# A change to a kernel

A Trainium2 kernel in raw Bass. Each change is traced through the code before it is run; then its result is given, and at the end why.

## The inputs

From the reference program:

~~~python
D_MODEL = 1024
BATCH = 1
SEQ = 256
DEPTH = 1
GRID_W = 64
CTX_LEN = 256
HEAD_DIM = 64
A_HEADS = 4
A_KV_HEADS = 2
A_WIDTH = A_HEADS * HEAD_DIM
A_KV_WIDTH = A_KV_HEADS * HEAD_DIM
HY_WIDTH = 256
HY_ORDER = 2
HY_IN = (HY_ORDER + 1) * HY_WIDTH
HY_BANDS = 16
HY_EMB_DIM = 1 + 2 * HY_BANDS
HY_HIDDEN = 64
HY_FILTER_CH = 2 * HY_ORDER * HY_WIDTH
HY_FAST_DECAY = 0.3
HY_SLOW_DECAY = 1.5
HY_TARGET = 1e-2
D_HEADS = 4
D_VALUE_DIM = 2 * HEAD_DIM
D_WIDTH = D_HEADS * D_VALUE_DIM
D_QK_WIDTH = D_HEADS * 2 * HEAD_DIM
MIX_WIDTH = A_WIDTH + HY_WIDTH + D_WIDTH
IN_SPLITS = (A_WIDTH, A_WIDTH + A_KV_WIDTH, A_WIDTH + 2 * A_KV_WIDTH, A_WIDTH + 2 * A_KV_WIDTH + HY_IN, A_WIDTH + 2 * A_KV_WIDTH + HY_IN + D_QK_WIDTH, A_WIDTH + 2 * A_KV_WIDTH + HY_IN + 2 * D_QK_WIDTH)
IN_WIDTH = A_WIDTH + 2 * A_KV_WIDTH + HY_IN + 2 * D_QK_WIDTH + D_WIDTH
D_FF = 2816
ROPE_THETA = 10000.0
Q_BLOCK = 128
EPS = 1e-6
DEPTH_2 = 2
HEAD_DIM_2 = D_MODEL // 16
SB_HEADS = 6
def setup_inputs(seed=0):
    out = dict(first_inputs(seed))
    for name, value in second_inputs(seed + 1).items():
        if name != "x":
            out[name + "_2"] = value
    return out
def setup_inputs(seed=0):
    import zlib
    import numpy as np
    out = dict(_drawn_inputs(seed))
    spreads = {}
    factors = {'norm1_g': 7.772,
     'norm2_g': 6.061,
     'qn_a': 8.0,
     'kn_a': 8.0,
     'qn_d': 8.0,
     'kn_d': 8.0,
     'lam_q1': 7.451,
     'lam_k1': 8.0,
     'lam_q2': 7.361,
     'lam_k2': 8.0,
     'hy_conv_b': 4.648,
     'hy_fb3': 5.408,
     'hy_freq': 8.0,
     'g_out': 6.52,
     'ffn_conv_b': 8.0,
     'sb_qn_g_2': 8.0,
     'sb_kn_g_2': 8.0,
     'ml_conv_b_2': 4.542,
     'ml_i_b_2': 64.0,
     'sg_vn_g_2': 64.0,
     'sg_b_2': 64.0,
     'out_g_2': 14.049,
     'norm2_g_2': 28.017}
    for name, (base, spread) in spreads.items():
        noise = np.random.default_rng([zlib.crc32(name.encode()), seed]).standard_normal(out[name].shape)
        drawn = base * np.exp(spread * noise) if base else spread * noise
        out[name] = jnp.asarray(drawn.astype(out[name].dtype))
    for name, factor in factors.items():
        out[name] = (out[name] * factor).astype(out[name].dtype)
    return out
~~~

## The kernel

This version passes the check below. Parts that the changes do not touch are left out, as marked.

~~~python
import math
from contextlib import ExitStack
import numpy as np
import concourse.bass as bass
from concourse import mybir
ALU = mybir.AluOpType
ACT = mybir.ActivationFunctionType
F32 = mybir.dt.float32
U32 = mybir.dt.uint32
AX = mybir.AxisListType
P = 128
D = 1024
KC = D // P
T = 256
TB = T // P
HD = 64
# ... lines 17 to 19 left out
X_COLS = A_COLS + 128 + 512
# ... lines 21 to 23 left out
IN_TILES = [(0, 384), (384, 384), (768, 512), (1280, 512), (1792, 256)]
# ... lines 25 to 29 left out
LAYERS = 2
# ... lines 31 to 33 left out
Z_COLS = 2444
# ... lines 35 to 41 left out
WSLOTS = 3
WSIZE = 4096
# ... lines 44 to 56 left out
MAIN = WSLOTS * WSIZE + 4096
# ... lines 58 to 63 left out
def gated_before(m):
    slots = PAIRS_U - 2 - FIRST_GATED
    return min(GBATCHES, max(0, -(-(m - FIRST_GATED) * GBATCHES // slots)))
# ... lines 67 to 79 stand in the diff
C1 = {}
_at = 0
for _name, _n in [("bmod", 48), ("n1g", 8), ("n2g", 8), ("hcw", 18), ("hcb", 6), ("gout", 8),
# ... lines 83 to 88 left out
for _name, _n in [("n1g", 8), ("n2g", 8), ("mcw", 24), ("mcb", 6), ("outg", 8), ("qg", 1), ("kg", 1),
# ... lines 90 to 93 left out
class Jobs:
    def __init__(self, full, free):
        self.full, self.free = full, free
        self.placed = [{} for _ in range(LAYERS + 1)]
# ... lines 98 to 104 left out
    def wait_full(self, eng, name):
        bank, n = self.where[name]
        eng.wait_ge(self.full[bank], n + 1)
    def wait_read(self, eng, name):
        bank, n = self.where[name]
        eng.wait_ge(self.free[bank], n + 1)
class Steps:
    def __init__(self, eng, sem):
        self.eng, self.sem, self.n = eng, sem, 0
    def __call__(self, ins):
        self.wait(self.later(ins))
    def later(self, ins):
        self.n += 1
        ins.then_inc(self.sem, 1)
# ... lines 119 to 121 left out
def build(nc, ins, out):
    ctx = ExitStack()
    with ctx:
# ... lines 125 to 131 left out
        jobs = Jobs(psum_full, psum_free)
        XT = sb("XT", [P, KC, T])
        HT = sb("HT", [P, KC, T])
        arena = sb("arena", [P, ARENA])
        WR = arena[:, 0:WSLOTS * WSIZE].rearrange("p (n c) -> p n c", n=WSLOTS)
        SQF = arena[:, WSLOTS * WSIZE:MAIN]
# ... lines 138 to 151 left out
        rstd = sb("rstd", [P, 2, T])
# ... lines 153 to 207 left out
        AC = view(cc_at + 4096, 2, 512)
# ... lines 209 to 211 left out
        CP2 = take(C2_COLS)
        wa_at = a_at[0]
        Z = take(TB, Z_COLS)
# ... lines 215 to 240 left out
        GR = [SQF[:, n * D:(n + 1) * D] for n in range(4)] + [take(D) for _ in range(RING - 4)]
# ... lines 242 to 246 left out
        RC = small[:, 80:82]
# ... lines 248 to 250 left out
        S1 = {n: sem(n) for n in (
            "consts_in", "x_in", "ctx_in", "silu_exp", "y_done", "filters_in", "windows_in", "rows_in", "params_in", "gain_in",
            "silu_c_ready", "x_squared", "ctx_squared", "sq_rooted", "normed", "h_ready", "sine_in",
            "sine_out", "filter_abs", "filter_norm", "lam_dots", "lam_exps", "heads_squared", "heads_mean",
            "heads_rooted", "heads_ready", "score_max", "probs_mixed", "yf_ready", "y_squared", "y_mean",
# ... lines 256 to 262 stand in the diff
            "onehot", "g_stored", "w_first", "acts_in", "v_used", "row_acts", "yp_ready",
            "yp_used", "x_done", "rows_used")
        S2 = {n: sem(n) for n in LAYER_NAMES}
# ... lines 266 to 268 left out
        def s(name):
            return S1[name] if name in S1 else S2[name]
        def since(name):
            return now[0] * COUNTS.get(name, 0)
# ... lines 273 to 275 left out
        def begin_layer(layer):
            now[0] = layer
            jobs.stage(layer + 1)
        ctx.enter_context(nc.allow_non_contiguous_dma("layouts"))
        block = ctx.enter_context(nc.Block())
        loads, first_tile = [], []
# ... lines 282 to 289 left out
        def mod_rows(t):
            return SQF[:, 3072 + (t % 2) * 512:3584 + (t % 2) * 512] if t >= MODS_BEFORE_ATTENTION else \
# ... lines 292 to 306 left out
        def _(pe):
# ... lines 308 to 322 left out
            def weights(src, width):
                n = len(loads)
                if callable(src):
                    src = src(now[0])
                tile = {"src": src, "width": width, "n": n, "last": None}
# ... lines 328 to 334 left out
            def square_sums(name, slot, ready=None):
                ps = begin(name)
                for k in range(KC):
                    if ready and k % 2 == 0:
                        pe.wait_ge(ready[0], ready[1] + k // 2 + 1)
                    last = mm(ps[:, 0:T], ONES, SQ[:, slot, k, :], k == 0, k == KC - 1)
                end(last, name)
# ... lines 342 to 362 left out
            def token_job(name, w, lhs, b, c0, width, ready=None, banks=range(8)):
                ps = begin(name, banks)
                for k in range(KC):
                    if ready:
                        pe.wait_ge(ready[0], ready[1] + k + 1)
                    last = mm(ps[:, 0:width], lhs[:, k, b * P:(b + 1) * P], w[:, k, c0:c0 + width],
                              k == 0, k == KC - 1)
                end(last, name)
            def transposes(name, parts, rows=P, banks=range(8)):
                ps = begin(name, banks)
                for j, part in enumerate(parts):
                    last = pe.transpose(ps[0:rows, j * P:(j + 1) * P], part, IDENT)
                end(last, name)
# ... lines 376 to 455 left out
            for t in range(2):
                c0 = X_COLS + 384 * t
# ... lines 458 to 499 left out
            def values(i):
                kind, b, h = ITEMS[i]
                jobs.wait_read(pe, f"pt{i}")
                c, width = ((h // 2) * HD, HD) if kind == "A" else (128 + h * P, P)
# ... lines 504 to 585 left out
            def up(f):
                tile, w = weights(ins["w_up"][f], WSIZE)
                w = w.rearrange("p (k n) -> p k n", k=KC)
                channel_job(f"fa{f}", w, HT, [0, P], range(4), (s("h_ready"), KC + 1) if f == 0 else None)
                used_up.append(tile)
                channel_job(f"fv{f}", w, HT, [2 * P, 3 * P], range(4))
            def down(f):
                tile, w = weights(ins["w_down"][f], 2 * D)
# ... lines 594 to 610 left out
            down(FC // 2 - 1)
            jobs.wait_full(pe, "down3")
            for layer in range(LAYERS):
# ... lines 614 to 620 stand in the diff
                    w = w.rearrange("p (k n) -> p k n", k=KC)
                    for b in range(TB):
# ... lines 623 to 631 stand in the diff
                    for j in range(3):
# ... lines 633 to 638 stand in the diff
                mm(ps[:, 0:MLH], LE, LF[:, 0, :], True, True)
                mm(ps[:, MLH:2 * MLH], ONES, LF[:, 0, :], True, False)
                end(mm(ps[:, MLH:2 * MLH], LE, LF[:, 1, :], False, True), "bc")
                token_tile(0)
# ... lines 643 to 647 left out
                token_tile(1)
# ... lines 649 to 669 left out
                def sb_exponents(h):
                    pe.wait_ge(s("sb_spm"), since("sb_spm") + h + 1)
# ... lines 672 to 676 left out
                def sb_values(h):
                    pe.wait_ge(s("sb_w"), since("sb_w") + h + 1)
# ... lines 679 to 692 left out
                def scores_between():
                    pe.wait_ge(s("sbk_ready"), since("sbk_ready") + 1)
# ... lines 695 to 738 left out
                for g in range(4):
# ... lines 740 to 743 left out
                    open_job(f"lo{g}", g, out_tiles[g // 2][1], HT, [g % 2 * 256, g % 2 * 256 + P], range(4, KC))
                for g in (0, 1):
                    jobs.wait_read(pe, f"y2t{g}")
                for g in range(4):
                    if g % 2 == 1:
                        used_up.append(out_tiles[g // 2][0])
                    close_job(f"lo{g}", out_tiles[g // 2][1], HT, [g % 2 * 256, g % 2 * 256 + P], range(4))
                square_sums("ls2", 0, (s("l_squared"), since("l_squared") + 4))
                pe.wait_ge(s("keys_in"), since("keys_in") + 16)
                def sub_scores(t, b):
# ... lines 754 to 757 left out
                        last = mm(ps[:, j * NK:(j + 1) * NK], QP[:, 4 * t + j, b * P:(b + 1) * P],
                                  KEYS[:, (4 * t + j) * NK:(4 * t + j + 1) * NK], True, True)
# ... lines 760 to 767 stand in the diff
                        if j == 1:
                            used_up.append(tile)
                        channel_job(f"pq{2 * t + j}", w, XG, [j * 256, j * 256 + P],
                                    ready=(s("x_weighted"), since("x_weighted")) if t == 0 and j == 0 else None)
                        if t:
# ... lines 773 to 779 stand in the diff
                    for a in range(2):
                        if a == 1:
                            used_up.append(tile)
                        ps = begin(f"u{2 * q + a}", LOWER)
                        for x in range(2):
                            c = (2 * a + x) * P
                            for k in range(KC):
                                last = mm(ps[:, x * TD:(x + 1) * TD], w[:, k, c:c + P], HT[:, k, 0:TD],
# ... lines 788 to 806 left out
                def expert_values(q):
                    tile, w = weights(lambda layer: ins["peer_v_2"].rearrange("l e d -> (l e) d")[
# ... lines 809 to 818 left out
                    tile["last"] = (s("v_used"), since("v_used") + q + 1)
# ... lines 820 to 849 left out
        def _(act):
# ... lines 851 to 856 left out
            def copy_out(name, dst, src):
                jobs.wait_full(act, name)
                act.activation(dst, src, ACT.Copy).then_inc(psum_free[jobs.where[name][0]], 1)
            def bank(name):
                return psum[jobs.where[name][0]]
            def free(name):
                return psum_free[jobs.where[name][0]]
            act.wait_ge(s("params_in"), 32)
            act.activation(CE[:, :, :], CS[:, :, :], ACT.Exp, scale=-1.0).then_inc(s("silu_exp"), 1)
            def modulation_row(t):
# ... lines 867 to 869 left out
                act.activation(mod_rows(t), bank(f"modr{t}")[:, :], ACT.Copy).then_inc(free(f"modr{t}"), 1)
# ... lines 871 to 884 left out
            act.activation(SQ[:, 0, :, :], XT[:, :, :], ACT.Square).then_inc(s("x_squared"), 1)
            modulation_row(3)
            act.wait_ge(s("consts_in"), 16)
            root("sq_rooted", rstd[:, 0, :], lambda: jobs.wait_read(act, "ssx"))
# ... lines 889 to 891 left out
            root("sq_rooted", rstd[:, 1, :], lambda: jobs.wait_read(act, "ssc"))
# ... lines 893 to 932 left out
            for g in range(3):
                jobs.wait_full(act, f"ut{g}")
                act.activation(U[:, :, g * 256:(g + 1) * 256],
                               bank(f"ut{g}")[:, :].rearrange("p (b c) -> p b c", b=TB),
                               ACT.Copy).then_inc(free(f"ut{g}"), 1)
# ... lines 938 to 967 left out
            def scaled_out(name, dst, g, col):
                jobs.wait_full(act, name)
                for j in range(2):
                    last = act.activation(dst[:, 2 * g + j, :], bank(name)[:, j * T:(j + 1) * T], ACT.Copy,
                                          scale=col(2 * g + j))
                last.then_inc(free(name), 1)
            for g in (0, 1):
                scaled_out(f"yt{g}", HT, g, lambda c: CP[:, C1["gout"] + c:C1["gout"] + c + 1])
# ... lines 976 to 979 left out
            for g in (2, 3):
                scaled_out(f"yt{g}", HT, g, lambda c: CP[:, C1["gout"] + c:C1["gout"] + c + 1])
            for g in range(4):
                jobs.wait_read(act, f"wo{g}")
                act.activation(SQ[:, 0, 2 * g:2 * g + 2, :], XT[:, 2 * g:2 * g + 2, :], ACT.Square
                               ).then_inc(s("x_squared"), 1)
            root("sq_rooted", rstd[:, 0, :], lambda: jobs.wait_read(act, "ss2"))
            shifted(2, HT, 24)
# ... lines 988 to 992 left out
            for layer in range(LAYERS):
                for g in range(4):
                    jobs.wait_read(act, f"y{g}" if layer else f"down{g}")
                begin_layer(layer)
                def squares(g):
                    act.activation(SQ[:, 0, 2 * g:2 * g + 2, :], XT[:, 2 * g:2 * g + 2, :], ACT.Square
                                   ).then_inc(s("l_squared"), 1)
# ... lines 1000 to 1009 stand in the diff
                steps(act.activation(GA[:, 6:8, 0:MLH], GA[:, 6:8, 0:MLH], ACT.Exp, scale=-1.0))
                act.activation(GA[:, 6:8, 0:MLH], GA[:, 6:8, 0:MLH], ACT.Ln, bias=1.0).then_inc(s("gate_ln"), 1)
                jobs.wait_read(act, "z41")
                act.activation(Z[:, :, MLO0:MLO0 + 384], Z[:, :, MLO0:MLO0 + 384], ACT.Exp,
                               scale=-1.0).then_inc(s("o_exp"), 1)
                act.wait_ge(s("ml_conv"), since("ml_conv") + 1)
                act.activation(SQF[:, 0:1536], MQ.rearrange("p c t -> p (c t)"), ACT.Exp,
                               scale=-1.0).then_inc(s("ml_exp"), 1)
# ... lines 1018 to 1020 left out
                steps(act.activation(Z[:, :, SG0:SG0 + 512], Z[:, :, SG0:SG0 + 512], ACT.Gelu_apprx_tanh))
                act.activation(SQF[:, 3072:3584].rearrange("p (b c) -> p b c", b=TB),
                               Z[:, :, SG0 + 256:SG0 + 512], ACT.Square).then_inc(s("sg_squared"), 1)
# ... lines 1024 to 1027 left out
                act.activation(SQF[:, 1536:3072].rearrange("p (b c) -> p b c", b=TB), Z[:, :, 0:768],
                               ACT.Square).then_inc(s("sbk_squared"), 1)
                root("sbk_rooted", small[:, 0:32], lambda: act.wait_ge(s("sbk_mean"), since("sbk_mean") + 1))
                act.wait_ge(s("ml_d"), since("ml_d") + 1)
                act.activation(ML_W[:, :, :], ML_W[:, :, :], ACT.Exp, scale=-1.0).then_inc(s("ml_w"), 1)
                jobs.wait_read(act, "mt")
                act.activation(GA[:, 12:14, 0:MLH], GA[:, 10:12, 0:MLH], ACT.Exp,
                               scale=-1.0).then_inc(s("expm"), 1)
                z_out(3, [0])
                act.wait_ge(s("layer_params_in"), since("layer_params_in") + 32)
                for g in range(3):
                    name = f"sqk{g}"
                    jobs.wait_full(act, name)
                    for j in range(2):
                        c = C2["qg"] if 2 * g + j < 3 else C2["kg"]
                        last = act.activation(QK2[:, 2 * g + j, :], bank(name)[:, j * T:(j + 1) * T], ACT.Copy,
                                              scale=CP2[:, c:c + 1])
                    last.then_inc(free(name), 1)
                z_out(3, [1])
                for h in range(SBH):
                    jobs.wait_full(act, f"sz{h}")
                    last = steps.later(act.activation(SB_W[:, h, :], bank(f"sz{h}")[:, 0:384], ACT.Abs))
                    if h % 3 == 2:
                        steps.wait(last)
                        done = steps.later(act.activation(SB_W[:, h - 2:h + 1, :], SB_W[:, h - 2:h + 1, :],
                                                          ACT.Exp, scale=-1.0))
                steps.wait(done)
                for h in range(0, SBH, 2):
                    act.activation(SB_W[:, h:h + 2, :], SB_W[:, h:h + 2, :], ACT.Ln, bias=1.0
                                   ).then_inc(s("sb_exp"), 1)
                y2_squares = SQF[:, 0:2048].rearrange("p (b c) -> p b c", b=TB)
                act.wait_ge(s("y2_done"), since("y2_done") + 1)
# ... lines 1060 to 1062 left out
                for h in range(SBH):
                    jobs.wait_read(act, f"se{h}")
                    act.activation(SB_W[:, h, :], SB_W[:, h, :], ACT.Exp).then_inc(s("sb_wexp"), 1)
# ... lines 1066 to 1068 left out
                for h in range(SBH):
                    copy_out(f"so{h}", Y2[:, :, h * HD:(h + 1) * HD],
# ... lines 1071 to 1074 left out
                for g in (2, 3):
                    scaled_out(f"y2t{g}", HT, g, lambda c: CP2[:, C2["outg"] + c:C2["outg"] + c + 1])
                act.wait_ge(s("y2_mean"), since("y2_mean") + 2)
                act.activation(y2_stats[:, :, 0:SBH], y2_stats[:, :, 0:SBH], ACT.Sqrt).then_inc(s("y2_rooted"), 1)
                for g in (0, 1):
                    scaled_out(f"y2t{g}", HT, g, lambda c: CP2[:, C2["outg"] + c:C2["outg"] + c + 1])
                act.dma_start(KEYS, ins["peer_keys_2"][bass.ds(layer * P, P), :]).then_inc(s("keys_in"), 16)
# ... lines 1082 to 1084 left out
                root("l_rooted", rstd[:, 0, :], lambda: jobs.wait_read(act, "ls2"))
                def sub_scores(t, b):
                    name = f"sc{b}{t}"
                    jobs.wait_full(act, name)
                    act.activation(SC[:, b, t * 512:(t + 1) * 512], bank(name)[:, :], ACT.Copy,
                                   scale=RC[:, b:b + 1]).then_inc(free(name), 1)
                for t in range(4):
                    for j in range(2):
                        m = 2 * t + j
# ... lines 1094 to 1100 stand in the diff
                sub_scores(3, 0)
                def row_activations(g):
                    act.wait_ge(s("row_summed"), since("row_summed") + POOL_ROWS)
# ... lines 1104 to 1116 left out
                def gate_onehots(n):
                    act.wait_ge(s("onehot_raw"), since("onehot_raw") + n + 1)
                    for x in range(BATCH):
                        at = n * BATCH + x
                        rows = OH[:, 2 * (n % 2), x, :]
                        last = act.activation(rows, rows, ACT.Copy, scale=SELT[:, 2, at:at + 1])
                    last.then_inc(s("onehot"), 1)
                def gates_out(n):
                    jobs.wait_full(act, f"g{n}")
                    i = 2 * pairs_before(n)
                    act.activation(
                        WA[:, i:XTILES, n * BATCH:(n + 1) * BATCH].rearrange("p i t -> p t i"),
                        bank(f"g{n}")[:, :].rearrange("p (x i) -> p x i", x=BATCH)[:, :, i:XTILES], ACT.Copy
# ... lines 1130 to 1137 left out
                for m in range(PAIRS_U):
# ... lines 1139 to 1144 left out
                    if m == SELECT_AFTER + 1:
# ... lines 1146 to 1150 left out
                        act.wait_ge(s("gate_moved"), layer * 32 + 16)
# ... lines 1152 to 1162 left out
        def _(dve):
            begin_block()
            steps = Steps(dve, steps_dve)
            def bank(name):
                return psum[jobs.where[name][0]]
            def free(name):
                return psum_free[jobs.where[name][0]]
            def reading(name):
                jobs.wait_full(dve, name)
                return bank(name)
            def col(name, n=0):
                return CP[:, C1[name] + n:C1[name] + n + 1]
            def col2(name, n=0):
                return CP2[:, C2[name] + n:C2[name] + n + 1]
            def mean_square(name, slot):
                ps = reading(name)
                dve.tensor_scalar(rstd[:, slot, :], ps[:, 0:T], 1.0 / D, EPS, ALU.mult, ALU.add
                                  ).then_inc(free(name), 1)
# ... lines 1181 to 1272 left out
            def context_out(t):
                c0, width = IN_TILES[t]
# ... lines 1275 to 1390 left out
            for i in range(len(ITEMS) + 1):
# ... lines 1392 to 1406 left out
                if i == 10:
# ... lines 1408 to 1411 left out
                    dve.sem_inc(s("y_done"), 1)
# ... lines 1413 to 1423 left out
            dve.sem_inc(s("y_done"), 1)
# ... lines 1425 to 1435 left out
            for g in range(4):
                ps = reading(f"wo{g}")
                for j in range(2):
                    m = 2 * g + j
                    last = dve.scalar_tensor_tensor(XT[:, m, :], ps[:, j * T:(j + 1) * T], MOD[:, 16 + m, 0:1],
                                                    XT[:, m, :], ALU.mult, ALU.add)
# ... lines 1442 to 1444 left out
            mean_square("ss2", 0)
            normed_stream(2, HT, XT, 0, 2)
            def conv_gate(f):
                ps = reading(f"fa{f}")
                if f >= 2:
                    dve.wait_ge(s("gelu_a"), f - 1)
                for j in range(2):
                    c = 2 * f + j
                    a, src = AC[:, f % 2, j * T:(j + 1) * T], ps[:, j * T:(j + 1) * T]
                    steps(dve.tensor_scalar(a, src, col("fcw", FC + c), col("fcb", c), ALU.mult, ALU.add))
                    steps(dve.scalar_tensor_tensor(a[:, 1:T], src[:, 0:T - 1], col("fcw", c), a[:, 1:T],
                                                   ALU.mult, ALU.add))
                    last = dve.scalar_tensor_tensor(a[:, 0:T - 1], src[:, 1:T], col("fcw", 2 * FC + c),
# ... lines 1458 to 1462 left out
                dve.sem_inc(s("conv_a"), 1)
            def gate(f):
                ps = reading(f"fv{f}")
                dve.wait_ge(s("gelu_a"), f + 1)
                dve.tensor_tensor(GT[:, f % 2, :], ps[:, :], AG[:, f % 2, :], ALU.mult
# ... lines 1468 to 1473 stand in the diff
                gate(f - 1)
            gate(FC // 2 - 1)
            for n in range(4):
                ps = reading(f"down{n}")
                for j in range(2):
                    m = 2 * n + j
                    last = dve.scalar_tensor_tensor(XT[:, m, :], ps[:, j * T:(j + 1) * T], MOD[:, 40 + m, 0:1],
# ... lines 1481 to 1499 stand in the diff
                jobs.wait_read(dve, "z41")
                dve.tensor_tensor(GA[:, 4:6, 0:12], Z[:, :, IF0:IF0 + 12],
                                  bc(CP2[:, C2["ifb"]:C2["ifb"] + 12].unsqueeze(1), P, TB, 12), ALU.add
# ... lines 1503 to 1520 stand in the diff
                                         ALU.min, ALU.subtract).then_inc(s("gate_lf"), 1)
                dve.wait_ge(s("o_exp"), since("o_exp") + 1)
                o = Z[:, :, MLO0:MLO0 + 384]
                steps(dve.tensor_scalar(o, o, 1.0, None, ALU.add))
                steps(dve.reciprocal(o, o))
                dve.wait_ge(s("ml_exp"), since("ml_exp") + 1)
                e = SQF[:, 0:1536]
                steps(dve.tensor_scalar(e, e, 1.0, None, ALU.add))
                steps(dve.reciprocal(e, e))
# ... lines 1530 to 1533 left out
                ps = reading("bc")
# ... lines 1535 to 1539 left out
                steps(dve.tensor_reduce(small[:, 24:32], heads(SQF[:, 3072:3584], 8), AX.X, ALU.add))
                ps = reading("at")
# ... lines 1542 to 1545 left out
                ps = reading("mt")
                dve.tensor_tensor(GA[:, 10:12, 0:MLH], ps[:, 0:12].rearrange("p (b h) -> p b h", b=TB), BC,
                                  ALU.add).then_inc(free("mt"), 1)
                dve.wait_ge(s("sbk_squared"), since("sbk_squared") + 1)
                steps(dve.tensor_reduce(small[:, 0:24], heads(SQF[:, 1536:3072], 24), AX.X, ALU.add))
                dve.tensor_scalar(small[:, 0:32], small[:, 0:32], 1.0 / HD, EPS, ALU.mult, ALU.add
                                  ).then_inc(s("sbk_mean"), 1)
# ... lines 1553 to 1562 left out
                dve.sem_inc(s("ml_d"), 1)
                dve.wait_ge(s("sbk_rooted"), since("sbk_rooted") + 1)
# ... lines 1565 to 1568 left out
                dve.tensor_tensor(zqk, zqk, bc(st.unsqueeze(3), P, TB, 12, HD), ALU.mult
                                  ).then_inc(s("sbk_ready"), 1)
# ... lines 1571 to 1623 left out
                dve.sem_inc(s("y2_done"), 1)
                for h in range(SBH + 1):
                    if h < SBH:
                        dve.wait_ge(s("sb_exp"), since("sb_exp") + h // 2 + 1)
# ... lines 1628 to 1630 left out
                    if h >= 1:
                        jobs.wait_read(dve, f"sz{h - 1}")
                        diagonal(SB_W[:, h - 1, :], LT).then_inc(s("sb_spm"), 1)
# ... lines 1634 to 1638 left out
                for h in range(SBH + 1):
                    if h < SBH:
                        name = f"se{h}"
                        ps = reading(name)
                        dve.tensor_scalar(SB_W[:, h, :], ps[:, 0:384], 0.0, None, ALU.min).then_inc(free(name), 1)
                    if h >= 1:
                        dve.wait_ge(s("sb_wexp"), since("sb_wexp") + h)
                        diagonal(SB_W[:, h - 1, :], LT).then_inc(s("sb_w"), 1)
                def normalise(part):
                    steps(dve.reciprocal(st[:, :, part], st[:, :, part]))
# ... lines 1649 to 1659 left out
                for g in range(4):
                    ps = reading(f"lo{g}")
                    x = XT[:, 2 * g:2 * g + 2, :]
                    dve.tensor_tensor(x, ps[:, :].rearrange("p (a t) -> p a t", a=2), x, ALU.add
                                      ).then_inc(free(f"lo{g}"), 1)
                    jobs.wait_read(dve, f"lo{g}")
# ... lines 1666 to 1685 stand in the diff
                    for r in range(2):
                        for what in ("max", "index", "replace")[:3 - r]:
# ... lines 1688 to 1742 left out
                def row_dots(first, count):
                    for n in range(first, first + count):
                        g, j = n // TOPK, n % RING
                        if n % TOPK == 0 or n == POOL_ROWS:
                            dve.wait_ge(s("rows_moved"), layer * (16 + RGROUPS * 16) + 16 + max(g + 1, 2) * 16)
                        dve.wait_ge(gathered[j], layer * slot_uses(j) + (n // RING + 1) * 16)
# ... lines 1749 to 1778 left out
                def row_sums(first, count):
                    for n in range(first, first + count):
# ... lines 1781 to 1785 left out
                        dve.wait_ge(gathered[j], layer * slot_uses(j) + (m // RING + 1) * 16)
# ... lines 1787 to 1791 left out
                        if n % TOPK == TOPK - 1:
                            dve.sem_inc(s("yp_ready"), 1)
# ... lines 1794 to 1814 left out
                for m in range(FIRST_GATED, PAIRS_U):
                    if gated_before(m):
                        gate_second(m)
                    for n in range(gated_before(m), gated_before(m + 1)):
# ... lines 1819 to 1821 left out
                        if n == GBATCHES - 1:
                            for last in range(GBATCHES - 4, GBATCHES):
                                jobs.wait_read(dve, f"g{last}")
                            dve.sem_inc(s("w_first"), 1)
# ... lines 1826 to 1829 left out
                dve.wait_ge(s("gate_moved"), layer * 32 + 32)
# ... lines 1831 to 1835 left out
                for g in range(4):
                    ps = reading(f"y{g}")
# ... lines 1838 to 1845 stand in the diff
            begin_block()
            def slot_uses(j):
                return len(range(j, 2 * ROWS, RING)) * 16
            for layer in range(LAYERS):
                begin_layer(layer)
                def move_out(n, src, name):
                    pool.dma_start(bounce[n], src[P - ROW_TOKENS:P, NSEL:2 * NSEL]).then_inc(s(name), 16)
                def move_in(n, dst, name):
                    pool.wait_ge(s(name), layer * 32 + 16)
                    pool.sem_inc(tick, 1)
# ... lines 1856 to 1861 left out
                def gathers(table, first, count):
                    rows = ins[table].rearrange("l e d -> (l e) d")
# ... lines 1864 to 1880 left out
                pool.wait_ge(s("rows_moved"), layer * (16 + RGROUPS * 16) + 16)
                pool.sem_inc(tick, 1)
# ... lines 1883 to 1888 left out
                pool.wait_ge(s("idx_moved"), layer * 32 + 32)
                pool.sem_inc(tick, 1)
                def row_product(n):
                    j = n % RING
                    pool.wait_ge(gathered[j], layer * slot_uses(j) + (n // RING + 1) * 16)
                    pool.sem_inc(tick, 1)
                    pool.tensor_tensor(GR[j], GR[j], XNG[:, 0, :], ALU.mult).then_inc(s("row_product"), 1)
                gathers("peer_u_2", 0, RING)
                pool.wait_ge(s("rows_moved"), layer * (16 + RGROUPS * 16) + 48)
                pool.sem_inc(tick, 1)
# ... lines 1899 to 1911 left out
        def _(sp):
            begin_block()
            def load(dst, src, name):
                sp.dma_start(dst, src).then_inc(s(name), 16)
            def stream(tile, before, src):
# ... lines 1917 to 1919 left out
                dst = WR[:, n % WSLOTS, 0:tile["width"]]
                if len(src.shape) == 3:
                    dst = dst.rearrange("p (a d) -> p a d", a=src.shape[1])
                sp.dma_start(dst, src).then_inc(weights_in[n % WSLOTS], 16)
            load(CS[:, :, :], ins["c"], "params_in")
            load(CP[:, :], ins["cols_1"], "params_in")
            for n, tile in enumerate(loads):
                stream(tile, loads[n - WSLOTS], tile["src"])
                if n == 0:
                    load(FW1[0:33, :], ins["hy_fw1"], "filters_in")
                    load(FW2[0:64, :], ins["hy_fw2"], "filters_in")
                if n == 1:
                    load(XT[:, :, :], ins["x"], "x_in")
                    load(KON[:, :], ins["consts"], "consts_in")
                if n == 2:
                    load(CT[:, :, :], ins["ctx"], "ctx_in")
                if n == 4:
                    load(RP[:, :], ins["rows_1"], "rows_in")
                    load(FW3[0:65, :], ins["hy_fw3"], "windows_in")
                    load(DECAY[:, :, :], ins["decay"], "windows_in")
                    load(DFT[:, :, :, :], ins["dft"], "windows_in")
# ... lines 1941 to 1947 stand in the diff
                            sp.wait_ge(s("x_weighted"), since("x_weighted") + KC)
                        now[0] = layer
                        load(CP2[:, :], ins["cols_2"][layer * P:(layer + 1) * P, :], "layer_params_in")
                    if n == first_tile[layer] + 1:
                        now[0] = layer
                        jobs.stage(layer)
                        for g in range(4):
                            jobs.wait_full(sp, f"y{g}" if layer else f"down{g}")
                        load(WS.rearrange("p g t -> p (g t)"), ins["sg_w_2"][layer * P:(layer + 1) * P, :],
                             "layer_params_in")
            jobs.stage(LAYERS)
# ... lines 1959 to 1962 left out
def _tiles(w, width):
    k, n = w.shape
    return np.ascontiguousarray(w.reshape(k // P, P, n // width, width).transpose(2, 1, 0, 3)).reshape(
        n // width, P, (k // P) * width)
# ... lines 1967 to 2005 left out
def kernel(**inputs):
# ... lines 2007 to 2029 left out
    cols_2 = [cat([_columns(a["norm1_g_2"][l]), _columns(a["norm2_g_2"][l]), _columns(a["ml_conv_w_2"][l]),
# ... lines 2031 to 2058 left out
    ins = {k: nc.dram_tensor(f"in_{k}", v.shape, mybir.dt.from_np(v.dtype), kind="ExternalInput").ap()
# ... lines 2060 to 2064 left out
~~~

## The check

Each version is built for the chip and then run in the instruction-level simulator with its race detector on. The run must end, and the outputs must be finite and agree with the reference within bounds. A version can fail by a data race, a semaphore race, a deadlock, NaN or inf, wrong values, a read of memory that it has not written, or a refusal by the build. The simulator fills memory that was never written with NaN and refuses most reads of bytes that still belong to an earlier tile.

## Change 1, to the kernel above

~~~diff
--- before.py
+++ after.py
@@ -67,13 +67,13 @@
 def pairs_before(n):
     return next(m for m in range(PAIRS_U + 1) if gated_before(m) > n)
 COUNTS = dict.fromkeys((
-    "gate_in", "y2_done", "l_inverse", "sbk_squared", "sbk_mean", "sbk_rooted", "sbk_ready",
+    "gate_in", "y2_done", "sbk_squared", "sbk_mean", "sbk_rooted", "sbk_ready",
     "ml_conv", "ml_exp", "gate_ln", "gate_lf", "gate_a", "m_ready", "ml_d", "ml_w", "ml_v", "expm", "sg_squared",
     "sg_v", "o_exp", "ws_masked", "best_sub", "best_exp", "gate_ready", "w_first"), 1)
 COUNTS.update(dict.fromkeys(("sb_wexp", "sb_spm", "sb_w", "ml_d0", "ml_p"), 6))
 COUNTS.update(dict.fromkeys(("l_rooted", "ml_ready", "y2_squared", "y2_mean", "y2_rooted", "y2_ready"), 2))
 COUNTS.update(dict.fromkeys(("onehot_raw", "onehot", "g_stored"), GBATCHES))
-COUNTS.update(layer_params_in=32, keys_in=16, l_squared=8, l_normed=KC + 4, x_weighted=KC, column_ready=1, sb_exp=3,
+COUNTS.update(layer_params_in=32, keys_in=16, l_squared=8, l_normed=4, x_weighted=KC, z_weighted=KC, mq_scaled=6, column_ready=2, l_inverse=2, sb_exp=3,
               idx_ready=4, row_product=POOL_ROWS, row_summed=POOL_ROWS, v_used=XQ, row_acts=RGROUPS,
               acts_in=sum(gated_before(m) > 0 for m in range(PAIRS_U)), yp_ready=RGROUPS, yp_used=RGROUPS - 1,
               rows_used=2 * ROWS - POOL_ROWS)
@@ -256,7 +256,7 @@
             "y_rooted", "y_ready", "conv_a", "gelu_a", "gated")}
         LAYER_NAMES = (
             "layer_params_in", "keys_in", "gate_in", "sb_wexp", "y2_done", "l_squared", "l_rooted",
-            "l_normed", "x_weighted", "l_inverse", "column_ready", "sbk_squared", "sbk_mean", "sbk_rooted", "sbk_ready", "sb_exp", "sb_spm", "sb_w",
+            "l_normed", "x_weighted", "l_inverse", "column_ready", "z_weighted", "mq_scaled", "sbk_squared", "sbk_mean", "sbk_rooted", "sbk_ready", "sb_exp", "sb_spm", "sb_w",
             "ml_conv", "ml_exp", "ml_ready", "gate_ln", "gate_lf", "gate_a", "m_ready", "ml_d0", "ml_d",
             "ml_w", "ml_p", "ml_v", "expm", "sg_squared", "sg_v", "o_exp", "ws_masked", "y2_squared", "y2_mean",
             "y2_rooted", "y2_ready", "best_sub", "best_exp", "idx_ready", "row_product", "row_summed", "rows_moved", "onehot_raw", "idx_moved", "gate_ready", "gate_moved",
@@ -614,7 +614,9 @@
                 begin_layer(layer)
                 turn.clear()
                 first_tile.append(len(loads))
-                square_sums("ls1", 0, (s("l_squared"), since("l_squared")))
+                def inverse_columns(n):
+                    pe.wait_ge(s("l_inverse"), since("l_inverse") + n)
+                    transposes(f"rc{n}", [rstd[:, 0, b * P:(b + 1) * P] for b in range(TB)])
                 def token_tile(t, between=lambda: None):
                     c0, width = Z_TILES[t]
                     tile, w = layer_weights("w_in_2", KC * c0, KC * width)
@@ -623,9 +625,9 @@
                         if b == TB - 1:
                             between()
                             used_up.append(tile)
-                        token_job(f"z{t}{b}", w, HT, b, 0, width, (s("l_normed"), since("l_normed")) if (t, b) == (4, 0) else None,
+                        token_job(f"z{t}{b}", w, HT, b, 0, width, (s("z_weighted"), since("z_weighted")) if (t, b) == (4, 0) else None,
                                   (6, 7) if (t, b) in ((3, 1), (2, 0), (2, 1)) else range(8))
-                token_tile(4)
+                token_tile(4, between=lambda: square_sums("ls1", 0, (s("l_squared"), since("l_squared"))))
                 for t in range(2):
                     tile, w = layer_weights("w_in_2", KC * (Z_COLS + 384 * t), KC * 384)
                     w = w.rearrange("p (k n) -> p k n", k=KC)
@@ -633,6 +635,8 @@
                         if j == 2:
                             used_up.append(tile)
                         channel_job(f"mq{3 * t + j}", w, HT, [j * P])
+                        if (t, j) == (0, 0):
+                            inverse_columns(1)
                 token_tile(5)
                 pe.wait_ge(s("gate_lf"), since("gate_lf") + 1)
                 ps = begin("bc")
@@ -760,8 +764,7 @@
                     end(last, name)
                 for t in range(4):
                     if t == 1:
-                        pe.wait_ge(s("l_inverse"), since("l_inverse") + 1)
-                        transposes("rc2", [rstd[:, 0, b * P:(b + 1) * P] for b in range(TB)])
+                        inverse_columns(2)
                     tile, w = layer_weights("peer_wq_2", t * WSIZE, WSIZE)
                     w = w.rearrange("p (k n) -> p k n", k=KC)
                     for j in range(2):
@@ -773,7 +776,7 @@
                             sub_scores(t - 1, 1 - j)
                 sub_scores(3, 1)
                 sub_scores(3, 0)
-                pe.wait_ge(s("l_normed"), since("l_normed") + KC + 4)
+                pe.wait_ge(s("l_normed"), since("l_normed") + 4)
                 def expert_scores(q):
                     tile, w = weights(lambda layer: ins["peer_ut_2"][bass.ds(layer * (XQ * P) + q * P, P), :], WSIZE)
                     w = w.rearrange("p (k n) -> p k n", k=KC)
@@ -1000,10 +1003,14 @@
                 def z_out(t, blocks=range(TB)):
                     c0, width = Z_TILES[t]
                     for b in blocks:
-                        copy_out(f"z{t}{b}", Z[:, b, c0:c0 + width], bank(f"z{t}{b}")[:, 0:width])
+                        name = f"z{t}{b}"
+                        jobs.wait_full(act, name)
+                        act.activation(Z[:, b, c0:c0 + width], bank(name)[:, 0:width], ACT.Copy,
+                                       scale=RC[:, b:b + 1]).then_inc(free(name), 1)
                 for g in range(4):
                     squares(g)
                 root("l_rooted", rstd[:, 0, :], lambda: jobs.wait_read(act, "ls1"))
+                act.wait_ge(s("column_ready"), since("column_ready") + 1)
                 z_out(4)
                 act.wait_ge(s("gate_in"), since("gate_in") + 1)
                 steps(act.activation(GA[:, 6:8, 0:MLH], GA[:, 4:6, MLH:2 * MLH], ACT.Abs))
@@ -1094,7 +1101,7 @@
                         copy_out(f"pq{m}", QP[:, 2 * m:2 * m + 2, :],
                                  bank(f"pq{m}")[:, :].rearrange("p (a t) -> p a t", a=2))
                         if t == 1 and j == 0:
-                            act.wait_ge(s("column_ready"), since("column_ready") + 1)
+                            act.wait_ge(s("column_ready"), since("column_ready") + 2)
                         if t:
                             sub_scores(t - 1, 1 - j)
                 sub_scores(3, 1)
@@ -1468,6 +1475,11 @@
                                   ).then_inc(s("gated"), 1)
                 dve.wait_ge(s("gated"), f + 1)
                 dve.sem_inc(free(f"fv{f}"), 1)
+            def weighted(layer, g):
+                dve.wait_ge(S2["layer_params_in"], layer * 32 + 16)
+                for k in (2 * g, 2 * g + 1):
+                    dve.tensor_scalar(HT[:, k, :], XT[:, k, :], col2("n1g", k), None, ALU.mult
+                                      ).then_inc(S2["z_weighted"], 1)
             conv_gate(0)
             for f in range(1, FC // 2):
                 conv_gate(f)
@@ -1481,19 +1493,24 @@
                                                     XT[:, m, :], ALU.mult, ALU.add)
                 last.then_inc(free(f"down{n}"), 1)
                 jobs.wait_read(dve, f"down{n}")
+                weighted(0, n)
             for layer in range(LAYERS):
                 begin_layer(layer)
                 def slot_uses(j):
                     return len(range(j, 2 * ROWS, RING)) * 16
-                def layer_norm(n, gain):
+                def inverse(n):
                     mean_square(f"ls{n}", 0)
                     dve.wait_ge(s("l_rooted"), since("l_rooted") + n)
-                    steps(dve.reciprocal(rstd[:, 0, :], rstd[:, 0, :]))
-                    for k in range(KC):
-                        dve.scalar_tensor_tensor(HT[:, k, :], XT[:, k, :], col2(gain, k), rstd[:, 0, :],
-                                                 ALU.mult, ALU.mult).then_inc(s("l_normed"), 1)
+                    dve.reciprocal(rstd[:, 0, :], rstd[:, 0, :]).then_inc(s("l_inverse"), 1)
+                    dve.wait_ge(s("l_inverse"), since("l_inverse") + n)
+                def inverse_columns(n):
+                    ps = reading(f"rc{n}")
+                    dve.tensor_copy(RC, ps[:, 0:T].rearrange("p (b t) -> p b t", b=TB)[:, :, 0]
+                                    ).then_inc(free(f"rc{n}"), 1)
+                    jobs.wait_read(dve, f"rc{n}")
+                    dve.sem_inc(s("column_ready"), 1)
+                inverse(1)
                 dve.wait_ge(s("layer_params_in"), since("layer_params_in") + 32)
-                layer_norm(1, "n1g")
                 dve.tensor_tensor(WS[:, :, :], WS[:, :, :], bc(LE.unsqueeze(1), P, 4, P), ALU.mult
                                   ).then_inc(s("ws_masked"), 1)
                 jobs.wait_read(dve, "z40")
@@ -1503,18 +1520,21 @@
                                   ).then_inc(s("gate_in"), 1)
                 for c in range(6):
                     name = f"mq{c}"
-                    ps = reading(name)
+                    src = SQF[:, 2048 + c % 2 * T:2048 + (c % 2 + 1) * T]
+                    dve.tensor_tensor(src, reading(name)[:, 0:T], rstd[:, 0, :], ALU.mult).then_inc(free(name), 1)
+                    if c == 0:
+                        inverse_columns(1)
+                    jobs.wait_read(dve, name)
                     m = MQ[:, c, :]
-                    steps(dve.tensor_scalar(m, ps[:, 0:T], col2("mcw", 18 + c), col2("mcb", c), ALU.mult, ALU.add))
+                    steps(dve.tensor_scalar(m, src, col2("mcw", 18 + c), col2("mcb", c), ALU.mult, ALU.add))
                     for back in (1, 2, 3):
-                        last = dve.scalar_tensor_tensor(m[:, back:T], ps[:, 0:T - back],
+                        last = dve.scalar_tensor_tensor(m[:, back:T], src[:, 0:T - back],
                                                         col2("mcw", (3 - back) * 6 + c), m[:, back:T],
                                                         ALU.mult, ALU.add)
                         if back < 3:
                             steps(last)
-                    last.then_inc(free(name), 1)
-                for c in range(6):
-                    jobs.wait_read(dve, f"mq{c}")
+                    last.then_inc(s("mq_scaled"), 1)
+                dve.wait_ge(s("mq_scaled"), since("mq_scaled") + 6)
                 dve.sem_inc(s("ml_conv"), 1)
                 dve.wait_ge(s("gate_ln"), since("gate_ln") + 1)
                 dve.scalar_tensor_tensor(LF, GA[:, 4:6, MLH:2 * MLH], 0.0, GA[:, 6:8, 0:MLH],
@@ -1666,20 +1686,13 @@
                     for k in (2 * g, 2 * g + 1):
                         dve.tensor_scalar(XG[:, k, :], XT[:, k, :], col2("n2g", k), None, ALU.mult
                                           ).then_inc(s("x_weighted"), 1)
-                mean_square("ls2", 0)
-                dve.wait_ge(s("l_rooted"), since("l_rooted") + 2)
-                dve.reciprocal(rstd[:, 0, :], rstd[:, 0, :]).then_inc(s("l_inverse"), 1)
-                dve.wait_ge(s("l_inverse"), since("l_inverse") + 1)
+                inverse(2)
                 dve.wait_ge(s("x_weighted"), since("x_weighted") + KC)
                 for g in range(4):
                     dve.tensor_tensor(HT[:, 2 * g:2 * g + 2, :], XG[:, 2 * g:2 * g + 2, :],
                                       bc(rstd[:, 0, :].unsqueeze(1), P, 2, T), ALU.mult
                                       ).then_inc(s("l_normed"), 1)
-                ps = reading("rc2")
-                dve.tensor_copy(RC, ps[:, 0:T].rearrange("p (b t) -> p b t", b=TB)[:, :, 0]
-                                ).then_inc(free("rc2"), 1)
-                jobs.wait_read(dve, "rc2")
-                dve.sem_inc(s("column_ready"), 1)
+                inverse_columns(2)
                 LOW = -3.0e38
                 def top16(lists):
                     done = [0] * len(lists)
@@ -1838,8 +1851,9 @@
                     x = XT[:, 2 * g:2 * g + 2, :]
                     dve.tensor_tensor(x, ps[:, :].rearrange("p (a t) -> p a t", a=2), x, ALU.add
                                       ).then_inc(free(f"y{g}"), 1)
-                for g in range(4):
                     jobs.wait_read(dve, f"y{g}")
+                    if layer + 1 < LAYERS:
+                        weighted(layer + 1, g)
             dve.sem_inc(s("x_done"), 1)
         @block.gpsimd
         def _(pool):
@@ -1941,7 +1955,7 @@
                 if n == 5:
                     load(GAIN, ins["gains_1"], "gain_in")
                 for layer in range(LAYERS):
-                    if n == first_tile[layer] - 3:
+                    if n == first_tile[layer] - 1:
                         if layer == 0:
                             sp.wait_ge(s("gated"), FC // 2)
                         else:
~~~

### Trace

1. The hunks, in order.
- COUNTS: `l_inverse` becomes 2 per layer, `l_normed` 4, `column_ready` 2; new `z_weighted` 8 (KC) and `mq_scaled` 6.
- LAYER_NAMES: the two new semaphores are declared.
- PE layer start: `ls1` moves between the z40 and z41 jobs. A helper `inverse_columns(n)` waits on `l_inverse` and transposes rstd into `rc{n}`.
- PE token jobs: z40 waits on `z_weighted`. `inverse_columns(1)` follows mq0.
- PE query part: `inverse_columns(2)` replaces the rc2 lines, and the `l_normed` wait becomes +4.
- ACT: `z_out` scales by `RC[:, b:b + 1]`. `column_ready` +1 is awaited before `z_out(4)`, and +2 in the query part.
- DVE: `weighted(layer, g)` writes HT from XT and CP2 after down{n} and y{g}.
- DVE: `layer_norm` is replaced by `inverse(n)`, and `inverse_columns(n)` is added.
- DVE mq loop: PSUM is scaled into SQF 2048..2559, the convolution reads that copy, and `inverse_columns(1)` is called at c == 0.
- DVE second norm: the helpers are used.
- DVE end of layer: a per-g wait, then `weighted(layer + 1, g)`.
- SP: the CP2 load moves from tile first_tile-3 to first_tile-1.

2. Counts. Per layer, `l_inverse` is incremented in `inverse(1)` and `inverse(2)`: 2. `column_ready` is incremented in both `inverse_columns` calls: 2. `l_normed` has the four `tensor_tensor` increments: 4. `z_weighted` has four g times two k: 8, layer 0's after the down jobs and layer 1's at the end of layer 0. `mq_scaled` has one per c: 6. All agree with COUNTS. The PE base for layer 1 is 8, and `weighted(1, g)` takes `z_weighted` from 9 to 16, so that base is right.

3. Do the early HT writes collide with PE reads? `weighted(0, 0)` runs after DVE has read down0. PE's last FFN reads of HT, in fv10, precede down(10) on PE, where matmuls complete in program order as the TensorE page states. For layer 1, y0 full follows the u jobs that read HT. XT is complete too: `jobs.wait_read(dve, f"down{n}")` or the y{g} wait stands before each `weighted`. No collision appears there.

4. Is CP2 present for `weighted`? SP at n == first_tile[0]-1 streams the last down tile, waits for `gated` to reach FC//2, then loads CP2. The gates do not need anything SP issues after that wait, so SP passes. In layer 1 the load waits for layer 0's `x_weighted` of 8. The n2g reads that produce it are the last printed CP2 reads of that layer, and ACT's outg reads reach it through the y2t, lo and XG chain.

5. Is the threshold in `dve.wait_ge(S2["layer_params_in"], layer * 32 + 16)` unambiguous? Two DMAs increment this semaphore by 16 each: CP2 at first_tile-1 and WS at first_tile+1. SP issues WS after waiting for down0..down3 to be full, and no printed line makes it wait for CP2's completion. The Trainium skill's page on DMA says that with two DMAs in flight on one semaphore, an intermediate count may be filled by the later one. If CP2 is slow, WS increments can help reach 16 while DVE is in `weighted(0, g)`. This is a possible semaphore race, and layer 1 has the same form at 48.

6. The start of layer 0, with each engine followed in its own order.
- DVE: down0..3 with `weighted`, then `inverse(1)`.
- PE: z40 after `z_weighted` 1..8, then ls1 after `l_squared` 1..4, then z41, mq0, the wait for `l_inverse` 1, and rc1.
- ACT: waits for the down reads, squares, then `root("l_rooted", ...)` waits until DVE has read ls1.
DVE's `mean_square("ls1", 0)` frees ls1, ACT roots, `l_rooted` reaches 1, and the reciprocal sets `l_inverse` to 1. The chain closes up to here.

7. What does ACT do next? It executes `act.wait_ge(s("column_ready"), since("column_ready") + 1)`, value 1 in layer 0, and only then `z_out(4)`. `z_out(4)` holds the only evacuation of z40 and z41, with `.then_inc(free(name), 1)`. So the free counts of the z40 and z41 banks do not rise before `column_ready` is 1.

8. Who raises `column_ready` to 1? The printed increment is `dve.sem_inc(s("column_ready"), 1)` in DVE's `inverse_columns`, first called under `if c == 0:` in the mq loop. Which DVE lines stand before that call?
- `inverse(1)`
- `dve.wait_ge(s("layer_params_in"), since("layer_params_in") + 32)`
- the WS multiply
- `jobs.wait_read(dve, "z40")`
- `jobs.wait_read(dve, "z41")`
- the GA `tensor_tensor` incrementing `gate_in`
- then `for c in range(6)`.
DVE therefore waits for ACT to read z40 before it reaches `inverse_columns(1)`.

9. Can the z40 wait be met some other way? `wait_read` is `eng.wait_ge(self.free[bank], n + 1)`: n+1 frees of that bank, of which z40's own is the last. The next user of that bank cannot be freed first, since it must wait for z40's free before it is begun. ACT is the only printed reader of z40, and it is behind `column_ready`. The cycle is:
- DVE waits at z40 for ACT's `free` increment.
- ACT waits for `column_ready` 1.
- `column_ready` 1 is later in DVE's own stream.
Both queues are strict FIFO, so neither can skip ahead. PE can produce rc1, because `l_inverse` is already 1, but no engine reads rc1 until DVE moves. No timing breaks the cycle, and layer 0 never passes it.

10. The former code had no such cycle: its ACT ran `z_out(4)` with no column wait, so DVE's z40 wait was satisfied by ACT alone. The added scale by RC creates the dependence of z40's evacuation on a DVE action placed after the z40 wait.

11. The remaining places, briefly. The mq scratch alternates 2048..2303 and 2304..2559 of SQF. ACT's early `ml_exp` write covers 0..1535, and its gelu squares start at 3072. Within one c, the wait for `free(name)` orders the scaled copy before the convolution reads it. The write for c+2 follows the last convolution read for c on the same in-order queue, with several awaited instructions between. `tensor_tensor` takes PSUM and SBUF inputs, one from PSUM, which is legal. RC is a [P, 1] scale per block, legal on ScalarE. Before the second RC write, later z tiles have been evacuated through the y2 and lo chain. In the query part, `inverse_columns(2)` keeps the order of the old rc2 lines.

12. Weighing. The cycle of steps 7 to 9 is certain on every schedule. The shared `layer_params_in` threshold of step 5 is met earlier in program order, but only as a possibility that depends on DMA completion and on how the detector treats it. The forecast is that the run stops with DVE at the z40 wait and ACT at the `column_ready` wait in layer 0, with a reported semaphore race on `layer_params_in` as the lesser alternative.

Verdict before the run: it deadlocks (chance of passing: 2 in 100).

### Result

The version failed with a semaphore race.

~~~text
SemaphoreRace: SP (I-16326) increments semaphore 157:layer_params_in from 16 to 32 and is not ordered after DVE (I-10643)'s wait for it >= 16, which can be met by SP (I-16317) (incremented it to 16) and also by this update: on hardware the wait may pass after either.
~~~

## Trying a fix

Step 5 found it: I-16317 is the CP2 load, I-16326 the WS load, I-10643 the wait in `weighted(0, g)`. SP must see CP2's 16 before loading WS; layer 1 is covered too. The cycle of steps 7 to 9 needs `inverse_columns(1)` before DVE's z40 wait.

~~~diff
--- before.py
+++ after.py
@@ -1511,4 +1511,5 @@
                     dve.sem_inc(s("column_ready"), 1)
                 inverse(1)
+                inverse_columns(1)
                 dve.wait_ge(s("layer_params_in"), since("layer_params_in") + 32)
                 dve.tensor_tensor(WS[:, :, :], WS[:, :, :], bc(LE.unsqueeze(1), P, 4, P), ALU.mult
@@ -1523,6 +1524,4 @@
                     src = SQF[:, 2048 + c % 2 * T:2048 + (c % 2 + 1) * T]
                     dve.tensor_tensor(src, reading(name)[:, 0:T], rstd[:, 0, :], ALU.mult).then_inc(free(name), 1)
-                    if c == 0:
-                        inverse_columns(1)
                     jobs.wait_read(dve, name)
                     m = MQ[:, c, :]
@@ -1968,4 +1967,5 @@
                         for g in range(4):
                             jobs.wait_full(sp, f"y{g}" if layer else f"down{g}")
+                        sp.wait_ge(s("layer_params_in"), since("layer_params_in") + 16)
                         load(WS.rearrange("p g t -> p (g t)"), ins["sg_w_2"][layer * P:(layer + 1) * P, :],
                              "layer_params_in")
~~~

The WS increment now follows the CP2 increment that the 16 or 48 threshold counts, so it cannot stand in for it. DVE reads rc1 before waiting for z40; PE reaches rc1 through z41 and mq0 without that evacuation, so the cycle opens. Semaphore totals stay unchanged. The remaining risk is the left-out bank choice, or another use of SQF 2048..2559 or of `small` that the early stop hid. Chance of passing: 80 in 100.

The patched version passed the check.

The run confirms both edits together, in the simulator and not on a chip; neither was tested alone. The patch cures the fault and gives up an overlap: SP holds the WS load, and all it issues later, until CP2 has landed. "SP must see CP2's 16" is too strong, since a semaphore for CP2 alone would serve too. Likewise the z40 and z41 waits, with the `GA` operation that reads Z behind them, could move to after the `inverse_columns(1)` call instead. No other printed wait needs mending.

## Why change 1 failed

For a wait for at least a count, an increment that it did not count is safe when ordered after the wait, or after the increments that it counted. The WS increment was ordered after neither. Before the change the printed waits asked for `+ 32`, which takes both loads of the layer.

A chip could be harmed too. The Trainium skill's DMA page says that increments of two DMAs in flight on one semaphore can mix to reach 16 before the first has landed. `col2("n1g", k)` could then read stale CP2. That outcome is not run.

The trace in hindsight. Step 5 found the reported pair, but step 12 ranked it second as something that "depends on DMA completion". The assumption left unchecked was that a slow CP2 load is needed. The missing order is enough for the check.

Step 12 rightly noted that the shared threshold is met earlier in program order, but did not conclude that the race would be reported first. SP needs only down0 to down3 full before the WS load, once its weight tiles are streamed. The cycle of steps 7 to 9 closes later, and SP's load does not depend on it.

The cycle follows from the printed code, but the failing run did not show it. The patched version does not have it: `inverse_columns(1)` now stands before `jobs.wait_read(dve, "z40")`.

To carry over. When a change adds a wait for part of the total on a semaphore that two DMAs raise, check that the second DMA is issued only after that wait or after the first DMA's increment. Rank such an unordered pair by where its instructions stand relative to any deadlock, not by how likely the bad timing is.
